# A change to a kernel

A Trainium2 kernel in Tile. Each change is traced through the code before it is run; then its result is given, and at the end why.

## The inputs

From the reference program:

~~~python
D_MODEL = 1024
BATCH = 1
SEQ = 256
DEPTH = 2
HEAD_DIM = 64
MIX_HEADS = 12
MIX_WIDTH = MIX_HEADS * HEAD_DIM
MEM_HEADS = 4
MEM_WIDTH = MEM_HEADS * HEAD_DIM
MEM_LEN = 256
CONV_WIDTH = 3
ROPE_DIM = HEAD_DIM // 4
ROPE_THETA = 500000.0
MOBA_BLOCK = 256
MOBA_TOPK = 3
MOBA_Q_CHUNK = 16
D_FF = 2816
N_EXPERTS = 8
TOP_K = 2
LN_EPS = 1e-5
N_A_LAYERS = DEPTH // 2
N_B_LAYERS = DEPTH - N_A_LAYERS
N_DENSE = (DEPTH + 1) // 2
N_MOE = DEPTH // 2
DEEPNORM_ALPHA = float((2 * DEPTH) ** 0.25)
DEEPNORM_BETA = float((8 * DEPTH) ** -0.25)
ATTN_SCALE = HEAD_DIM ** -0.5
kernel_name = 'hybrid_shortconv_moba_yoco_deepnorm_moe'
_drawn_inputs = setup_inputs
def setup_inputs(seed: int = 0) -> dict:
    key = jax.random.key(seed)
    ks = jax.random.split(key, 20)
    f32 = jnp.float32
    def nrm(k, shape, scale):
        return jax.random.normal(k, shape, f32) * scale
    x = nrm(ks[0], (BATCH, SEQ, D_MODEL), 1.0)
    mem = nrm(ks[1], (BATCH, MEM_LEN, D_MODEL), 1.0)
    offset = jax.random.randint(ks[2], (BATCH, 1), 0, 1024, dtype=jnp.int32)
    positions = offset + jnp.arange(SEQ, dtype=jnp.int32)[None, :]
    w_in_a = nrm(ks[3], (N_A_LAYERS, D_MODEL, 3 * MIX_WIDTH + MEM_WIDTH), D_MODEL ** -0.5)
    conv_a = nrm(ks[4], (N_A_LAYERS, CONV_WIDTH, MIX_WIDTH), CONV_WIDTH ** -0.5)
    w_q_b = nrm(ks[5], (N_B_LAYERS, D_MODEL, MIX_WIDTH + MEM_WIDTH), D_MODEL ** -0.5)
    w_kv_shared = nrm(ks[6], (D_MODEL, 2 * MIX_WIDTH), D_MODEL ** -0.5)
    w_mem_kv = nrm(ks[7], (DEPTH, D_MODEL, 2 * MEM_WIDTH), D_MODEL ** -0.5)
    w_o = nrm(ks[8], (DEPTH, MIX_WIDTH + MEM_WIDTH, D_MODEL), (MIX_WIDTH + MEM_WIDTH) ** -0.5 * DEEPNORM_BETA)
    ln1_g = 1.0 + nrm(ks[9], (DEPTH, D_MODEL), 0.02)
    ln1_b = nrm(ks[10], (DEPTH, D_MODEL), 0.02)
    ln2_g = 1.0 + nrm(ks[11], (DEPTH, D_MODEL), 0.02)
    ln2_b = nrm(ks[12], (DEPTH, D_MODEL), 0.02)
    w_gu_dense = nrm(ks[13], (N_DENSE, D_MODEL, 2 * D_FF), D_MODEL ** -0.5)
    w_down_dense = nrm(ks[14], (N_DENSE, D_FF, D_MODEL), D_FF ** -0.5 * DEEPNORM_BETA)
    w_router = nrm(ks[15], (N_MOE, D_MODEL, N_EXPERTS), D_MODEL ** -0.5)
    w_gu_moe = nrm(ks[16], (N_MOE, N_EXPERTS, D_MODEL, 2 * D_FF), D_MODEL ** -0.5)
    w_down_moe = nrm(ks[17], (N_MOE, N_EXPERTS, D_FF, D_MODEL), D_FF ** -0.5 * DEEPNORM_BETA)
    return {'x': x, 'mem': mem, 'positions': positions, 'w_in_a': w_in_a, 'conv_a': conv_a,
            'w_q_b': w_q_b, 'w_kv_shared': w_kv_shared, 'w_mem_kv': w_mem_kv, 'w_o': w_o,
            'ln1_g': ln1_g, 'ln1_b': ln1_b, 'ln2_g': ln2_g, 'ln2_b': ln2_b,
            'w_gu_dense': w_gu_dense, 'w_down_dense': w_down_dense, 'w_router': w_router,
            'w_gu_moe': w_gu_moe, 'w_down_moe': w_down_moe}
def setup_inputs(seed=0):
    import zlib
    import numpy as np
    out = dict(_drawn_inputs(seed))
    spreads = {}
    factors = {}
    for name, (base, spread) in spreads.items():
        noise = np.random.default_rng([zlib.crc32(name.encode()), seed]).standard_normal(out[name].shape)
        drawn = base * np.exp(spread * noise) if base else spread * noise
        out[name] = jnp.asarray(drawn.astype(out[name].dtype))
    for name, factor in factors.items():
        out[name] = (out[name] * factor).astype(out[name].dtype)
    return out
~~~

## The kernel

This version passes the check below. Parts that the changes do not touch are left out, as marked.

~~~python
from contextlib import ExitStack, contextmanager
import numpy as np
import concourse.bacc as _bacc
import concourse.bass as bass
import concourse.tile as tile
from concourse import mybir
from concourse._compat import with_exitstack
from concourse.bass_utils import run_bass_kernel_spmd
from concourse.masks import make_identity
F32 = mybir.dt.float32
F32R = mybir.dt.float32r
BF16 = mybir.dt.bfloat16
I32 = mybir.dt.int32
AF = mybir.ActivationFunctionType
OP = mybir.AluOpType
AX = mybir.AxisListType
P = 128
D = 1024
KT = 8
S = 256
TB = 2
HD = 64
MIX = 768
MEMW = 256
DFF = 2816
NF = DFF // P
NE = 8
PC = 2048
ALPHA = float(4 ** 0.25)
EPS = 1e-5
SCALE = 0.125
OFF = 1000.0
INV_FREQ = (1.0, 0.1939227432012558, 0.03760603070259094, 0.007292664609849453, 0.0014142135623842478,
            0.00027424818836152554, 5.3182957344688475e-05, 1.0313385246263351e-05)
@with_exitstack
def trunk_kernel(ctx: ExitStack, tc: tile.TileContext, x, mem, positions, w_in_a, conv_a, w_q_b,
# ... lines 37 to 40 left out
    const = ctx.enter_context(pool("const"))
    ring = ctx.enter_context(pool("ring"))
    res = ctx.enter_context(pool("res"))
    small = ctx.enter_context(pool("small"))
# ... lines 45 to 52 left out
    class Stream:
# ... lines 54 to 58 left out
        def add(self, *specs):
            self.specs += specs
        def slots(self, pool, tag, bufs):
            self.pools.append([pool, tag, bufs, 0])
        def load(self, limit=None):
# ... lines 64 to 71 left out
                raw = p[0].tile([P, PC], F32, name="raw", tag=p[1], bufs=p[2])
# ... lines 73 to 80 left out
        def high(self):
            raw, n, _ = self.raw[self.n_hi]
            hi = ring.tile([P, PC], F32R, name="hi", tag="hi", bufs=SPL)
            nc.scalar.copy(hi[:, :n], raw[:, :n])
            self.parts[self.n_hi] = [hi[:, :n].rearrange("p (a b) -> p a b", a=self.specs[self.n_hi][1][0])]
            self.n_hi += 1
        def low(self):
            raw, n, p = self.raw.pop(self.n_lo)
            lo = ring.tile([P, PC], F32R, name="lo", tag="lo", bufs=SPL)
            hi = self.parts[self.n_lo][0]
            v = lo[:, :n].rearrange("p (a b) -> p a b", a=hi.shape[1])
            nc.vector.tensor_sub(v, raw[:, :n].rearrange("p (a b) -> p a b", a=hi.shape[1]), hi)
            self.parts[self.n_lo].append(v)
            self.n_lo += 1
            p[3] -= 1
            self.load()
        def pump(self):
            while not self.held:
                if self.n_hi < min(self.n_dma, self.n_done + SPL):
                    self.high()
                    if self.n_lo < self.n_hi - LAG:
                        self.low()
                else:
                    return
        def get(self, n=1):
            got = []
            for _ in range(n):
                while self.n_hi <= self.n_got:
                    self.high()
                while self.n_lo <= self.n_got:
                    self.low()
                got.append(self.parts.pop(self.n_got))
                self.n_got += 1
            return got
        def done(self):
            self.n_done += 1
            self.pump()
        @contextmanager
        def hold(self):
            self.held = True
# ... lines 121 to 127 stand in the diff
        return w.rearrange("(k p) c -> p k c", p=P)
    def split(hi, lo, src):
        nc.scalar.copy(hi, src)
        nc.vector.tensor_sub(lo, src, hi)
    identf = const.tile([P, P], F32, name="identf")
# ... lines 133 to 136 left out
    xh = act.tile([P, KT, S], F32R, name="xh", tag="xh")
    xl = act.tile([P, KT, S], F32R, name="xl", tag="xl")
    def trans_split(src, hi, lo, tb, halves=(0, 1)):
        for h in halves:
            pt = bank()
            for i in range(4):
# ... lines 143 to 150 stand in the diff
            if i % every == every - 1 and tasks:
                t = tasks.pop(0)
                if t:
                    t()
        for t in tasks:
            if t:
                t()
        return v
    def prod_ws(n, nb, ah, al):
        v = bank2()[:, :nb * S].rearrange("p (i t) -> p i t", i=nb)
        kt = 0
        for _ in range(n):
            w_hi, w_lo = st.get()[0]
            for k in range(w_hi.shape[1]):
                for i in range(nb):
                    w_h, w_l = w_hi[:, k, i * P:(i + 1) * P], w_lo[:, k, i * P:(i + 1) * P]
                    mm(v[:, i], w_h, ah[:, kt], start=(kt == 0 and i % 2 == 0))
                    mm(v[:, i], w_h, al[:, kt], start=False)
                    mm(v[:, i], w_l, ah[:, kt], start=False)
                kt += 1
                if k + 1 < w_hi.shape[1]:
                    yield v
            st.done()
            yield v
    def prod_ts(dst, piece, ah, al, kt0=0, first=True, done=True):
        w_hi, w_lo = piece
        for k in range(w_hi.shape[1]):
            kt = kt0 + k
            for a, w in ((ah, w_hi), (ah, w_lo), (al, w_hi)):
                for j, d in enumerate(dst):
                    n = d.shape[-1]
                    mm(d, a(kt), w[:, k, j * 512:j * 512 + n], start=first)
                first = False
            if k + 1 < w_hi.shape[1]:
                yield
# ... lines 186 to 230 stand in the diff
        def scores(self):
            mx = small.tile([P, 2, 2], F32, name="sm_m", tag="sm_m", bufs=2)
            sm = small.tile([P, 2, 2], F32, name="sm_s", tag="sm_s", bufs=2)
            self.p = []
            ps = []
            for qb in range(2):
                nk = P * (qb + 1) if self.causal else S
                s = bank()[:, :2 * nk].rearrange("p (h k) -> p h k", h=2)
# ... lines 239 to 259 stand in the diff
                ps = bank()
                for qb in range(2):
                    for kb in range(2):
                        if self.causal and kb > qb:
                            continue
                        nc.tensor.transpose(ps[:, kb * S + qb * P:kb * S + (qb + 1) * P],
                                            self.p[qb][0][:, h, kb * P:(kb + 1) * P], identf)
# ... lines 267 to 278 stand in the diff
            for kb in range(2):
                q0 = kb * P if self.causal else 0
# ... lines 281 to 288 stand in the diff
            out.append((w[:, k:k + q, c0:c0 + n], (q, n)))
            k += q
        return out
    W_O_ORDER = ((0, 2, 6, 4), (6, 0, 2, 4))
    def wo_specs(l):
        return [(rows(w_o[l])[:, k:k + 2], (2, D)) for k in W_O_ORDER[l]]
    w_in, w_kv, w_q = rows(w_in_a[0]), rows(w_kv_shared), rows(w_q_b[0])
    wg = w_gu_dense[0].rearrange("(k p) (s f) -> p k s f", p=P, s=2)
    wd = rows(w_down_dense[0])
    NG = NF // 2
    TAIL = 3
# ... lines 300 to 306 stand in the diff
        return (wd[:, 2 * g:2 * g + 2], (2, D))
    for g in range(NG):
        st.add(*up_specs(g))
# ... lines 310 to 316 stand in the diff
    wgu = [w_gu_moe[0, e].rearrange("(k p) (s f) -> p k s f", p=P, s=2) for e in range(NE)]
    wdn = [rows(w_down_moe[0, e]) for e in range(NE)]
    STEPS = [(e, c) for e in range(NE) for c in range(len(CH))]
    def expert_up(e, c):
        f0, nf = CH[c]
        w, step = nf * P, PC // (2 * nf * P)
        return [(wgu[e][:, k:k + step, :, f0 * P:f0 * P + w], (step, 2, w)) for k in range(0, KT, step)]
    def expert_down(e, c):
        f0, nf = CH[c]
        return [(wdn[e][:, f0 + j:f0 + j + 2], (2, D)) for j in range(0, nf, 2)]
    def expert_specs():
        for i, s in enumerate(STEPS):
            st.add(*expert_up(*s))
            if i:
                st.add(*expert_down(*STEPS[i - 1]))
        st.add(*expert_down(*STEPS[-1]))
    expert_specs()
    st.load(1)
    xt = res.tile([P, TB, D], F32, name="xt", tag="xt", bufs=2)
# ... lines 336 to 348 stand in the diff
    km = act.tile([P, 2, 2, S], F32, name="km")
    vm = act.tile([P, 2, MEMW], F32, name="vm")
    conv = st_mem.enter_context(pool("conv"))
    cT = conv.tile([P, 6, S], F32, name="cT")
    zT = conv.tile([P, 6, S + 2], F32, name="zT")
    yT = cT
    cw = conv.tile([P, 18], F32, name="cw")
    memT_h = conv.tile([P, KT, S], F32R, name="memT_h")
    memT_l = conv.tile([P, KT, S], F32R, name="memT_l")
    cw_in = conv.tile([18, P], F32, name="cw_in")
    nc.gpsimd.dma_start(cw_in, conv_a[0].rearrange("k (b p) -> (k b) p", p=P))
# ... lines 360 to 366 stand in the diff
    ptc = bank()
    nc.tensor.transpose(ptc[:, :18], cw_in, identf[:18, :18])
    nc.vector.tensor_copy(cw, ptc[:, :18])
    v = last(prod_ws(2, 4, xh, xl))
    nc.scalar.copy(cT[:, 4:6], v[:, 0:2])
    nc.vector.tensor_tensor(zT[:, 0:2, 2:], cT[:, 0:2], v[:, 2:4], op=OP.mult)
    def conv_taps(i):
        nc.vector.tensor_scalar(yT[:, i], zT[:, i, 2:], cw[:, 12 + i:13 + i], None, op0=OP.mult)
# ... lines 375 to 377 left out
    turns = [lambda tb=tb, h=h: trans_split(mem_t[:, tb], memT_h, memT_l, tb, (h,))
             for h in range(2) for tb in range(TB)]
    v = last(prod_ws(2, 4, xh, xl), turns, every=2)
    for h in range(2):
        nc.vector.tensor_tensor(zT[:, 2 + 2 * h:4 + 2 * h, 2:], cT[:, 2 + 2 * h:4 + 2 * h],
                                v[:, 2 * h:2 * h + 2], op=OP.mult)
    v = last(prod_ws(1, 2, xh, xl), [lambda: conv_taps(0), None, lambda: conv_taps(1), None, lambda: conv_taps(2)])
    nc.scalar.copy(qm, v)
    def mem_keys(tasks=()):
# ... lines 387 to 399 stand in the diff
                     mh[:, 6 + i], ml[:, 6 + i]) for i in range(2)]
    mem_keys([lambda: conv_taps(3), None, lambda: conv_taps(4), None, lambda: conv_taps(5)])
# ... lines 402 to 414 stand in the diff
    gate_out(v, 4)
    st_att.close()
    def wo_dst():
        pt = bank2()
        return [pt[:, :512], pt[:, 512:]]
    def wo_prod(l, dst, pc, i, tb, done):
        k0 = W_O_ORDER[l][i]
        sl = slice(tb * P, (tb + 1) * P)
        last(prod_ts(dst, pc, lambda k: mh[:, k0 + k, sl], lambda k: ml[:, k0 + k, sl], first=(i == 0), done=done))
    x1 = res.tile([P, TB, D], F32, name="xt", tag="xt", bufs=2)
    pcs = st.get(4)
    for tb in range(TB):
        dst = wo_dst()
        for i in range(4):
# ... lines 429 to 437 stand in the diff
    hT = {}
    dn = [[bank(), bank()] for tb in range(TB)]
    def up(g):
        v = last(prod_ws(2, 4, xh, xl))
        sg = ffn.tile([P, 2, S], F32, name="sg", tag="sg", bufs=2)
        hh = ffn.tile([P, 2, S], F32R, name="hh", tag="hh", bufs=TAIL + 1)
        hl = ffn.tile([P, 2, S], F32R, name="hl", tag="hl", bufs=TAIL + 1)
        nc.scalar.activation(sg, v[:, 0:2], AF.Silu)
        nc.vector.tensor_tensor(sg, sg, v[:, 2:4], op=OP.mult)
        split(hh, hl, sg)
        hT[g] = (hh, hl)
    def down(g, pc, tb, done):
# ... lines 450 to 457 stand in the diff
                down(g - 1, pc, tb, tb == 1)
    pcs = st.get(TAIL)
    x2 = res.tile([P, TB, D], F32, name="xt", tag="xt", bufs=2)
    for tb in range(TB):
        for i in range(TAIL):
# ... lines 463 to 472 stand in the diff
    qT = att.tile([P, 6, S], F32, name="qT")
    nc.gpsimd.memset(kb[0:HD, :, 1, :], 0.0)
    nc.gpsimd.memset(kb[HD:P, :, 0, :], 0.0)
    identb = att.tile([P, P], BF16, name="identb")
    make_identity(nc, identb)
    maskb = att.tile([P, P], BF16, name="maskb")
# ... lines 479 to 512 stand in the diff
            yield from prod_ts([pt[:, 512:MIX] if i == 2 else pt[:, :512]], pc, lambda k: xh[:, k, sl],
                               lambda k: xl[:, k, sl], kt0=4 * (i % 2), first=(i != 1), done=done and tb == 1)
    def rope(pt, tb):
# ... lines 516 to 531 stand in the diff
        for i in range(n):
# ... lines 533 to 544 stand in the diff
    trans_split(x2[:, 0], xh, xl, 0)
    pcs = st.get(3)
    for tb in range(TB):
        if tb:
            trans_split(x2[:, 1], xh, xl, 1)
        pt = bank2()
        last(token_prod(pt, pcs, tb))
        kt[tb] = rope(pt, tb)
    v = last(prod_ws(1, 2, xh, xl), [None, turn_task(kt, 0, 0, 4, True), None, turn_task(kt, 0, 4, 2, True)])
    nc.scalar.copy(qm, v)
    units = mem_units(att)
# ... lines 556 to 558 left out
    pt = bank2()
# ... lines 560 to 562 left out
    pt = bank2()
# ... lines 564 to 568 left out
    def value_rows(tb, tasks):
        pt = bank2()
# ... lines 571 to 577 left out
    dst = [wo_dst(), wo_dst()]
# ... lines 579 to 596 left out
    wo_prod(1, dst[0], pcs[2], 2, 0, False)
    u[5].values()
    x3 = res.tile([P, TB, D], F32, name="xt", tag="xt", bufs=2)
    wo_prod(1, dst[0], pcs[3], 3, 0, False)
    layer_norm(x3[:, 0], x2[:, 0], dst[0], gb)
    wo_prod(1, dst[1], pcs[2], 2, 1, True)
    wo_prod(1, dst[1], pcs[3], 3, 1, False)
# ... lines 604 to 629 stand in the diff
    for tb in range(TB):
        xf = moe.tile([P, KT, P], F32, name="xf", tag="y", bufs=2)
        for h in range(2):
# ... lines 633 to 647 stand in the diff
    mx = rt("r_mx", [P, TB])
    pe, sel, rank, gates, slot = rt("r_p"), rt("r_sel"), rt("r_rank"), rt("r_gates"), rt("r_slot")
    g4, e4 = [moe.tile(T4, F32, name=n, tag="sT", bufs=3) for n in ("r_g4", "r_e4")]
# ... lines 651 to 672 stand in the diff
        nc.scalar.activation(pe, pe, AF.Exp)
        nc.vector.tensor_tensor(pe, pe, sel, op=OP.mult)
        nc.vector.tensor_reduce(mx, pe, axis=AX.X, op=OP.add)
        nc.vector.reciprocal(mx, mx)
        nc.vector.tensor_tensor(gates, pe, mx[:, :, None].to_broadcast(T3), op=OP.mult)
        nc.vector.tensor_reduce(cnt, ps[:, 2 * NE:3 * NE], axis=AX.X, op=OP.max)
        nc.vector.tensor_copy(cnti, cnt)
    acc = x3
    def experts(part):
        xg, oneh, turned, hts = {}, {}, {}, {}
# ... lines 683 to 693 stand in the diff
        def gather(e, k):
            so = oneh[e][0]
            ps = bank()
            for j, src in enumerate((xth, xtl)):
                for tb in range(TB):
# ... lines 699 to 715 stand in the diff
        def up(e, c, k0, k1):
            f0, nf = CH[c]
            g = xg[e]
            w = nf * P
            if k0 == 0:
                up.pt = bank2()
            step = PC // (2 * w)
            dst = [up.pt[:, 0:512]] + ([up.pt[:, 512:1024]] if nf == 4 else [])
            for k in range(k0, k1, step):
                last(prod_ts(dst, st.get()[0], lambda t: g[:, t, 0], lambda t: g[:, t, 1], kt0=k, first=(k == 0)))
                if tasks:
                    t = tasks.pop(0)
                    if t:
# ... lines 729 to 737 stand in the diff
            h = hts[e, c]
            ps = bank()
            for i in range(nf):
# ... lines 741 to 748 stand in the diff
            hh, hl = hts[e, c]
            if c == 0:
                down.y = [bank(), bank()]
            for j in range(0, nf, 2):
                last(prod_ts(down.y, st.get()[0], lambda t: hh[:, t], lambda t: hl[:, t], kt0=j,
                             first=(c == 0 and j == 0)))
# ... lines 755 to 779 stand in the diff
            for tb in range(TB):
                nc.vector.tensor_scalar(acc[:, tb], x3[:, tb], ALPHA, None, op0=OP.mult)
        for i, (e, c) in enumerate(STEPS):
            if e % 2 == 1 and e + 1 < NE and c == 1:
                tasks += gather_tasks(e + 1)
            up(e, c, 0, 4)
# ... lines 786 to 795 left out
        for t in tasks + scatter_tasks(STEPS[-1][0]):
            t()
    experts(0)
    n_max = nc.values_load(cnti[0:1, 0:1], min_val=0, max_val=S)
    with tc.If(n_max > P):
        expert_specs()
# ... lines 802 to 810 stand in the diff
    for name, a in inputs.items():
        a = np.ascontiguousarray(np.asarray(a))
        arrays[f"in_{name}_dram"] = a
        aps[name] = nc.dram_tensor(f"in_{name}_dram", a.shape, mybir.dt.from_np(a.dtype),
                                   kind="ExternalInput").ap()
    shape = tuple(np.shape(inputs["x"]))
# ... lines 817 to 821 left out
~~~

## The check

Each version is built for the chip and then run in the instruction-level simulator with its race detector on. The run must end, and the outputs must be finite and agree with the reference within bounds. A version can fail by a data race, a semaphore race, a deadlock, NaN or inf, wrong values, a read of memory that it has not written, or a refusal by the build. The simulator fills memory that was never written with NaN and refuses most reads of bytes that still belong to an earlier tile. Tile gives a tile its slot at its first write; tiles of one tag take their slots in the order in which the code first writes them, while other ready work may be reordered; a deadlock over slots is found when the kernel is built.

## Change 1, to the kernel above

~~~diff
--- before.py
+++ after.py
@@ -121,7 +121,7 @@
             yield
             self.held = False
             self.pump()
-    RAW, RAW2, SPL, LAG = 3, 4, 4, 1
+    RAW, RAW2, SPL, LAG = 3, 5, 4, 1
     st = Stream()
     st.slots(ring, "raw", RAW)
     def rows(w):
@@ -143,8 +143,7 @@
                 nc.tensor.transpose(pt[:, i * P:(i + 1) * P], src[:, (4 * h + i) * P:(4 * h + i + 1) * P],
                                     identf)
             ptv = pt.rearrange("p (a b) -> p a b", a=4)
-            if True:
-                split(hi[:, 4 * h:4 * h + 4, tb * P:(tb + 1) * P], lo[:, 4 * h:4 * h + 4, tb * P:(tb + 1) * P], ptv)
+            split(hi[:, 4 * h:4 * h + 4, tb * P:(tb + 1) * P], lo[:, 4 * h:4 * h + 4, tb * P:(tb + 1) * P], ptv)
     def last(gen, tasks=(), every=1):
         tasks, v = list(tasks), None
         for i, v in enumerate(gen):
@@ -186,45 +185,51 @@
         if done:
             st.done()
         yield
-    def newton_rsqrt(v):
-        y = small.tile([P, 1], F32, name="rs_y", tag="rs_y", bufs=2)
-        i = small.tile([P, 1], I32, name="rs_i", tag="rs_i", bufs=2)
-        u = small.tile([P, 1], F32, name="rs_u", tag="rs_u", bufs=2)
+    def rsqrt_scaled(v, n):
+        z = small.tile([P, n], F32, name="rs_z", tag="rs_z", bufs=2)
+        i = small.tile([P, n], I32, name="rs_i", tag="rs_i", bufs=2)
+        u = small.tile([P, n], F32, name="rs_u", tag="rs_u", bufs=2)
         nc.vector.tensor_scalar(i, v.bitcast(I32), 1, None, op0=OP.logical_shift_right)
-        nc.vector.tensor_scalar(y.bitcast(I32), i, -1.0, float(0x5f3759df), op0=OP.mult, op1=OP.add)
+        nc.vector.tensor_scalar(z.bitcast(I32), i, -1.0, float(0x5f3759df), op0=OP.mult, op1=OP.add)
+        c = 1.0
         for _ in range(3):
-            nc.vector.scalar_tensor_tensor(u, y, v, y, op0=OP.mult, op1=OP.mult)
-            nc.vector.tensor_scalar(u, u, -0.5, 1.5, op0=OP.mult, op1=OP.add)
-            nc.vector.tensor_tensor(y, y, u, op=OP.mult)
-        return y
-    def ln_vectors(g, b):
-        gt = res.tile([P, D], F32, name="ln_g")
-        bt = res.tile([P, D], F32, name="ln_b")
-        for t, v in ((gt, g), (bt, b)):
-            nc.gpsimd.dma_start(t, bass.AP(tensor=v.tensor, offset=v.offset, ap=[[0, P], [1, D]]))
-        return gt, bt
+            if n == 1:
+                nc.vector.scalar_tensor_tensor(u, z, v, z, op0=OP.mult, op1=OP.mult)
+            else:
+                nc.vector.tensor_tensor(u, z, v, op=OP.mult)
+                nc.vector.tensor_tensor(u, u, z, op=OP.mult)
+            nc.vector.scalar_tensor_tensor(z, u, 3.0 / (c * c), z, op0=OP.subtract, op1=OP.mult)
+            c = -0.5 * c ** 3
+        return z
+    RS = -0.5 * 0.0625 ** 3
+    def ln_vectors(pool, g, b, tag="ln_gb", **k):
+        t = pool.tile([P, 2, D], F32, name="ln_gb", tag=tag, **k)
+        for i, v in enumerate((g, b)):
+            nc.gpsimd.dma_start(t[:, i], bass.AP(tensor=v.tensor, offset=v.offset, ap=[[0, P], [1, D]]))
+        nc.gpsimd.tensor_scalar(t[:, 0], t[:, 0], RS, None, op0=OP.mult)
+        return t
+    def ln_sums(dst, old, add):
+        stats = small.tile([P, 2, 6], F32, name="ln_st", tag="ln_st", bufs=2)
+        for h in range(2):
+            sl = slice(h * 512, (h + 1) * 512)
+            if add is not None:
+                nc.vector.scalar_tensor_tensor(dst[:, sl], old[:, sl], ALPHA, add[h], op0=OP.mult, op1=OP.add)
+            nc.vector.bn_stats(stats[:, h], dst[:, sl])
+        return stats
+    def ln_scale(mv, n):
+        v = small.tile([P, n], F32, name="ln_v", tag="ln_v", bufs=2)
+        nc.vector.tensor_scalar(v, mv[:, :, 1], EPS, None, op0=OP.add)
+        return rsqrt_scaled(v, n)
+    def ln_apply(dst, h, mean, z, gb):
+        sl = slice(h * 512, (h + 1) * 512)
+        nc.vector.scalar_tensor_tensor(dst[:, sl], dst[:, sl], mean, gb[:, 0, sl], op0=OP.subtract, op1=OP.mult)
+        nc.vector.scalar_tensor_tensor(dst[:, sl], dst[:, sl], z, gb[:, 1, sl], op0=OP.mult, op1=OP.add)
     def layer_norm(dst, old, add, gb):
-        if True:
-            st = small.tile([P, 2, 6], F32, name="ln_st", tag="ln_st", bufs=2)
-            for h in range(2):
-                sl = slice(h * 512, (h + 1) * 512)
-                if add is not None:
-                    nc.vector.scalar_tensor_tensor(dst[:, sl], old[:, sl], ALPHA, add[h], op0=OP.mult, op1=OP.add)
-                    t = dst
-                else:
-                    t = old
-                nc.vector.bn_stats(st[:, h], t[:, sl])
-            mv = small.tile([P, 2], F32, name="ln_mv", tag="ln_mv", bufs=2)
-            nc.vector.bn_aggr(mv, st)
-            v = small.tile([P, 1], F32, name="ln_v", tag="ln_v", bufs=2)
-            nc.vector.tensor_scalar(v, mv[:, 1:2], EPS, None, op0=OP.add)
-            r = newton_rsqrt(v)
-            for h in range(2):
-                sl = slice(h * 512, (h + 1) * 512)
-                nc.vector.scalar_tensor_tensor(dst[:, sl], t[:, sl], mv[:, 0:1], gb[0][:, sl],
-                                               op0=OP.subtract, op1=OP.mult)
-                nc.vector.scalar_tensor_tensor(dst[:, sl], dst[:, sl], r, gb[1][:, sl],
-                                               op0=OP.mult, op1=OP.add)
+        mv = small.tile([P, 1, 2], F32, name="ln_mv", tag="ln_mv", bufs=2)
+        nc.vector.bn_aggr(mv[:, 0], ln_sums(dst, old, add))
+        z = ln_scale(mv, 1)
+        for h in range(2):
+            ln_apply(dst, h, mv[:, 0, 0:1], z, gb)
     class Unit:
         def __init__(self, pool, q, k, v, causal, oh, ol):
             self.pool, self.q, self.k, self.v, self.causal, self.oh, self.ol = pool, q, k, v, causal, oh, ol
@@ -239,21 +244,19 @@
                 mm(s, self.q[:, qb * P:(qb + 1) * P], self.k[:, :, :nk], start=True)
                 if self.causal:
                     mm(s[:, :, nk - P:nk], identb, maskb[:, None, :].to_broadcast([P, 2, P]), start=False)
-                if True:
-                    nc.vector.tensor_reduce(mx[:, qb], s, axis=AX.X, op=OP.max)
+                nc.vector.tensor_reduce(mx[:, qb], s, axis=AX.X, op=OP.max)
                 ps.append((s, nk))
-            if True:
-                nc.vector.tensor_scalar(mx, mx, -SCALE, None, op0=OP.mult)
-                for qb, (s, nk) in enumerate(ps):
-                    p = self.pool.tile([P, 2, S], F32, name="prob", tag="prob", bufs=4)
-                    for h in range(2):
-                        nc.scalar.activation(p[:, h, :nk], s[:, h], AF.Exp, bias=mx[:, qb, h:h + 1], scale=SCALE,
-                                             accum_out=sm[:, qb, h:h + 1])
-                    self.p.append((p, nk))
-                nc.vector.reciprocal(sm, sm)
-                for qb, (p, nk) in enumerate(self.p):
-                    for h in range(2):
-                        nc.vector.tensor_scalar(p[:, h, :nk], p[:, h, :nk], sm[:, qb, h:h + 1], None, op0=OP.mult)
+            nc.vector.tensor_scalar(mx, mx, -SCALE, None, op0=OP.mult)
+            for qb, (s, nk) in enumerate(ps):
+                p = self.pool.tile([P, 2, S], F32, name="prob", tag="prob", bufs=4)
+                for h in range(2):
+                    nc.scalar.activation(p[:, h, :nk], s[:, h], AF.Exp, bias=mx[:, qb, h:h + 1], scale=SCALE,
+                                         accum_out=sm[:, qb, h:h + 1])
+                self.p.append((p, nk))
+            nc.vector.reciprocal(sm, sm)
+            for qb, (p, nk) in enumerate(self.p):
+                for h in range(2):
+                    nc.vector.tensor_scalar(p[:, h, :nk], p[:, h, :nk], sm[:, qb, h:h + 1], None, op0=OP.mult)
         def transp(self):
             self.pt = []
             for h in range(2):
@@ -267,12 +270,11 @@
                 t = self.pool.tile([P, 2, S], F32, name="probT", tag="probT", bufs=4)
                 tf = t.rearrange("p k q -> p (k q)")
                 e = nc.scalar.copy if h == 0 else nc.vector.tensor_copy
-                if True:
-                    if self.causal:
-                        e(t[:, 0], ps[:, 0:S])
-                        e(t[:, 1, P:], ps[:, S + P:])
-                    else:
-                        e(tf, ps)
+                if self.causal:
+                    e(t[:, 0], ps[:, 0:S])
+                    e(t[:, 1, P:], ps[:, S + P:])
+                else:
+                    e(tf, ps)
                 self.pt.append(t)
         def values(self):
             ps = bank()
@@ -281,8 +283,7 @@
                 for h in range(2):
                     mm(ps[h * HD:(h + 1) * HD, q0:S], self.v[kb][:, h * HD:(h + 1) * HD],
                        self.pt[h][:, kb, q0:], start=(kb == 0))
-            if True:
-                split(self.oh, self.ol, ps[:, :S])
+            split(self.oh, self.ol, ps[:, :S])
     def cols(w, c0, n, ks=None):
         out, k = [], 0
         for q in ks or [PC // n] * (KT * n // PC):
@@ -300,7 +301,8 @@
     wm = [rows(w_mem_kv[l]) for l in range(2)]
     st.add(*cols(w_in, MIX, 512, (1, 1, 2, 2, 2)), *cols(w_in, MIX + 512, 512), *cols(w_in, MIX + 1024, 512))
     st.add(*cols(w_in, 3 * MIX, MEMW), *cols(wm[0], 0, MEMW), *cols(wm[0], MEMW, MEMW))
-    st.add(*cols(w_in, 0, 512), *cols(w_in, 512, 256), *wo_specs(0), *cols(wm[1], 0, MEMW))
+    st.add(*cols(w_in, 0, 512), *cols(w_in, 512, 256), *wo_specs(0), *cols(wm[1], 0, MEMW),
+           *cols(wm[1], MEMW, MEMW))
     def up_specs(g):
         return [(wg[:, 4 * i:4 * i + 4, :, g * 256:(g + 1) * 256], (4, 2, 256)) for i in range(2)]
     def down_spec(g):
@@ -310,7 +312,7 @@
         if 0 < g <= NG - TAIL:
             st.add(down_spec(g - 1))
     st.add(*[down_spec(g) for g in range(NG - TAIL, NG)])
-    st.add(*cols(wm[1], MEMW, MEMW), *cols(w_kv, 0, 512), *cols(w_kv, 512, 256))
+    st.add(*cols(w_kv, 0, 512), *cols(w_kv, 512, 256))
     st.add(*cols(w_q, MIX, MEMW), *cols(w_q, 0, 512), *cols(w_q, 512, 256))
     st.add(*cols(w_kv, MIX, 512), *cols(w_kv, MIX + 512, 256), *wo_specs(1))
     CH = [(0, 4), (4, 4), (8, 4), (12, 4), (16, 4), (20, 2)]
@@ -336,13 +338,15 @@
     for tb in range(TB):
         nc.sync.dma_start(xt[:, tb], x[0, tb * P:(tb + 1) * P])
     st.load()
-    st.pump()
+    st.high()
+    st.low()
     mem_t = res.tile([P, TB, D], F32, name="xt", tag="xt", bufs=2)
     for tb in range(TB):
         nc.scalar.dma_start(mem_t[:, tb], mem[0, tb * P:(tb + 1) * P])
     for h in range(2):
         for tb in range(TB):
             trans_split(xt[:, tb], xh, xl, tb, (h,))
+    st.pump()
     mh = act.tile([P, KT, S], F32R, name="mh")
     ml = act.tile([P, KT, S], F32R, name="ml")
     qm = act.tile([P, 2, S], F32, name="qm")
@@ -360,7 +364,23 @@
     nc.gpsimd.memset(zT[:, :, 0:2], 0.0)
     nc.gpsimd.memset(km[0:HD, :, 1, :], 0.0)
     nc.gpsimd.memset(km[HD:P, :, 0, :], 0.0)
-    gb = ln_vectors(ln1_g[0], ln1_b[0])
+    gb = ln_vectors(act, ln1_g[0], ln1_b[0])
+    wr = const.tile([P, KT, NE], F32, name="wr")
+    nc.gpsimd.dma_start(wr, rows(w_router[0]))
+    iota = const.tile([P, 2, P], F32, name="iota")
+    nc.gpsimd.iota(iota, pattern=[[P, 2], [1, P]], base=-int(OFF), channel_multiplier=0,
+                   allow_small_or_imprecise_dtypes=True)
+    ones = const.tile([P, P], F32, name="ones")
+    nc.gpsimd.memset(ones, 1.0)
+    before = const.tile([P, P], F32, name="before")
+    nc.gpsimd.affine_select(before, ones, pattern=[[1, P]], compare_op=OP.is_gt, fill=0.0, base=0,
+                            channel_multiplier=-1)
+    lower = const.tile([P, TB, NE, NE], F32, name="lower")
+    nc.gpsimd.memset(lower, 1.0)
+    nc.gpsimd.affine_select(lower, lower, pattern=[[0, TB], [1, NE], [-1, NE]], compare_op=OP.is_gt, fill=0.0,
+                            base=0, channel_multiplier=0)
+    posi = const.tile([P, TB], I32, name="posi")
+    nc.gpsimd.dma_start(posi, positions[0].rearrange("(t p) -> p t", p=P))
     v = last(prod_ws(5, 4, xh, xl))
     for h in range(2):
         nc.scalar.copy(cT[:, 2 * h:2 * h + 2], v[:, 2 * h:2 * h + 2])
@@ -387,13 +407,13 @@
         v = last(prod_ws(1, 2, memT_h, memT_l), tasks)
         nc.scalar.copy(km[0:HD, :, 0, :], v[0:HD])
         nc.scalar.copy(km[HD:P, :, 1, :], v[HD:P])
-    def mem_values(tasks=()):
+    def mem_values(tasks=(), tasks2=()):
         pv = bank()
         pc = st.get()[0]
         for mb in range(2):
             sl = slice(mb * P, (mb + 1) * P)
             last(prod_ts([pv[:, mb * MEMW:(mb + 1) * MEMW]], pc, lambda k: memT_h[:, k, sl],
-                         lambda k: memT_l[:, k, sl], done=mb == 1), () if mb else tasks)
+                         lambda k: memT_l[:, k, sl], done=mb == 1), tasks2 if mb else tasks)
         nc.scalar.copy(vm.rearrange("p a b -> p (a b)"), pv)
     def mem_units(pool):
         return [Unit(pool, qm[:, i], km[:, i], [vm[:, kb, i * P:(i + 1) * P] for kb in range(2)], False,
@@ -402,13 +422,13 @@
     st_att = ExitStack()
     att = st_att.enter_context(pool("att0"))
     units = mem_units(att)
-    mem_values([None, units[0].scores, None, None, units[1].scores])
+    mem_values(tasks2=[None, units[0].scores, None, None, units[1].scores])
     def gate_out(v, i0):
         for h in range(v.shape[1] // 2):
             sl = slice(i0 + 2 * h, i0 + 2 * h + 2)
             nc.vector.tensor_tensor(yT[:, sl], yT[:, sl], v[:, 2 * h:2 * h + 2], op=OP.mult)
             split(mh[:, sl], ml[:, sl], yT[:, sl])
-    v = last(prod_ws(2, 4, xh, xl), [None, None, units[0].transp, None, units[1].transp, None, units[0].values,
+    v = last(prod_ws(2, 4, xh, xl), [None, None, None, units[0].transp, None, units[1].transp, units[0].values,
                                      units[1].values])
     gate_out(v, 0)
     v = last(prod_ws(1, 2, xh, xl))
@@ -429,9 +449,10 @@
             wo_prod(0, dst, pcs[i], i, tb, tb == 1 and i < 3)
         layer_norm(x1[:, tb], xt[:, tb], dst, gb)
     st.done()
-    gb = ln_vectors(ln2_g[0], ln2_b[0])
+    gb = ln_vectors(act, ln2_g[0], ln2_b[0])
     trans_split(x1[:, 0], xh, xl, 0)
     mem_keys()
+    mem_values()
     trans_split(x1[:, 1], xh, xl, 1)
     st_ffn = ExitStack()
     ffn = st_ffn.enter_context(pool("ffn"))
@@ -450,8 +471,37 @@
         hh, hl = hT[g]
         sl = slice(tb * P, (tb + 1) * P)
         last(prod_ts(dn[tb], pc, lambda k: hh[:, k, sl], lambda k: hl[:, k, sl], first=(g == 0), done=done))
+    posf = const.tile([P, TB], F32, name="posf")
+    cs = const.tile([P, TB, 2, 8], F32, name="cs")
+    sn = const.tile([P, TB, 2, 8], F32, name="sn")
+    ang = const.tile([P, TB, 8], F32, name="ang")
+    red = const.tile([P, TB, 8], F32, name="red")
+    def rope_tables():
+        nc.vector.tensor_copy(posf, posi)
+        for i, f in enumerate(INV_FREQ):
+            nc.vector.tensor_scalar(ang[:, :, i], posf, f, None, op0=OP.mult)
+        two_pi = 2.0 * np.pi
+        c1 = float(np.round(two_pi * 2 ** 8) / 2 ** 8)
+        c2 = float(np.round((two_pi - c1) * 2 ** 20) / 2 ** 20)
+        c3 = float(np.float32(two_pi - c1 - c2))
+        magic = float(1.5 * 2 ** 23)
+        limit = 3.1415925
+        for m in (4096.0, 1.0):
+            nc.vector.tensor_scalar(red, ang, float(1.0 / (two_pi * m)), magic, op0=OP.mult, op1=OP.add)
+            nc.vector.tensor_scalar(red, red, magic, None, op0=OP.subtract)
+            for c in (c1, c2, c3):
+                nc.vector.scalar_tensor_tensor(ang, red, -c * m, ang, op0=OP.mult, op1=OP.add)
+        nc.vector.tensor_scalar(ang, ang, limit, -limit, op0=OP.min, op1=OP.max)
+        nc.scalar.activation(sn[:, :, 1], ang, AF.Sin)
+        nc.vector.tensor_scalar(sn[:, :, 0], sn[:, :, 1], -1.0, None, op0=OP.mult)
+        nc.vector.scalar_tensor_tensor(red, ang, -1.0, ang, op0=OP.mult, op1=OP.max)
+        nc.vector.tensor_scalar(red, red, -1.0, float(np.pi / 2), op0=OP.mult, op1=OP.add)
+        nc.scalar.activation(cs[:, :, 0], red, AF.Sin)
+        nc.vector.tensor_copy(cs[:, :, 1], cs[:, :, 0])
     for g in range(NG):
         up(g)
+        if g == 2:
+            rope_tables()
         if 0 < g <= NG - TAIL:
             pc = st.get()[0]
             for tb in range(TB):
@@ -463,10 +513,9 @@
             down(NG - TAIL + i, pcs[i], tb, tb == 1 and i < TAIL - 1)
         layer_norm(x2[:, tb], x1[:, tb], dn[tb], gb)
     st.done()
-    mem_values()
     st_ffn.close()
     st_mem.close()
-    gb = ln_vectors(ln1_g[1], ln1_b[1])
+    gb = ln_vectors(act, ln1_g[1], ln1_b[1])
     att = st_att.enter_context(pool("att1"))
     kb = att.tile([P, 6, 2, S], F32, name="kb")
     vb = att.tile([P, 2, MIX], F32, name="vb")
@@ -479,34 +528,6 @@
     nc.gpsimd.memset(maskb, 0.0)
     nc.gpsimd.affine_select(maskb, maskb, pattern=[[-1, P]], compare_op=OP.is_ge, fill=-1e30, base=0,
                             channel_multiplier=1)
-    posi = att.tile([P, TB], I32, name="posi")
-    nc.gpsimd.dma_start(posi, positions[0].rearrange("(t p) -> p t", p=P))
-    posf = att.tile([P, TB], F32, name="posf")
-    nc.vector.tensor_copy(posf, posi)
-    cs = att.tile([P, TB, 2, 8], F32, name="cs")
-    sn = att.tile([P, TB, 2, 8], F32, name="sn")
-    ang = att.tile([P, TB, 8], F32, name="ang")
-    red = att.tile([P, TB, 8], F32, name="red")
-    for i, f in enumerate(INV_FREQ):
-        nc.vector.tensor_scalar(ang[:, :, i], posf, f, None, op0=OP.mult)
-    two_pi = 2.0 * np.pi
-    c1 = float(np.round(two_pi * 2 ** 8) / 2 ** 8)
-    c2 = float(np.round((two_pi - c1) * 2 ** 20) / 2 ** 20)
-    c3 = float(np.float32(two_pi - c1 - c2))
-    magic = float(1.5 * 2 ** 23)
-    limit = 3.1415925
-    for m in (4096.0, 1.0):
-        nc.vector.tensor_scalar(red, ang, float(1.0 / (two_pi * m)), magic, op0=OP.mult, op1=OP.add)
-        nc.vector.tensor_scalar(red, red, magic, None, op0=OP.subtract)
-        for c in (c1, c2, c3):
-            nc.vector.scalar_tensor_tensor(ang, red, -c * m, ang, op0=OP.mult, op1=OP.add)
-    nc.vector.tensor_scalar(ang, ang, limit, -limit, op0=OP.min, op1=OP.max)
-    nc.scalar.activation(sn[:, :, 1], ang, AF.Sin)
-    nc.vector.tensor_scalar(sn[:, :, 0], sn[:, :, 1], -1.0, None, op0=OP.mult)
-    nc.vector.scalar_tensor_tensor(red, ang, -1.0, ang, op0=OP.mult, op1=OP.max)
-    nc.vector.tensor_scalar(red, red, -1.0, float(np.pi / 2), op0=OP.mult, op1=OP.add)
-    nc.scalar.activation(cs[:, :, 0], red, AF.Sin)
-    nc.vector.tensor_copy(cs[:, :, 1], cs[:, :, 0])
     def token_prod(pt, pcs, tb, done=True):
         sl = slice(tb * P, (tb + 1) * P)
         for i, pc in enumerate(pcs):
@@ -516,16 +537,15 @@
         t = att.tile([P, 12, HD], F32, name="roped", tag="roped", bufs=2)
         a = att.tile([P, 12, 2, 8], F32, name="rot")
         tf = t.rearrange("p h d -> p (h d)")
-        if True:
-            nc.scalar.copy(tf[:, :512], pt[:, :512])
-            nc.scalar.copy(tf[:, 512:], pt[:, 512:MIX])
-            for s in range(2):
-                nc.vector.tensor_tensor(a[:, :, s], t[:, :, 8 * (1 - s):8 * (1 - s) + 8],
-                                        sn[:, tb, s][:, None, :].to_broadcast([P, 12, 8]), op=OP.mult)
-            nc.vector.tensor_tensor(t[:, :, 0:16], t[:, :, 0:16],
-                                    cs[:, tb].rearrange("p a b -> p (a b)")[:, None, :].to_broadcast([P, 12, 16]),
-                                    op=OP.mult)
-            nc.vector.tensor_tensor(t[:, :, 0:16], t[:, :, 0:16], a.rearrange("p h a b -> p h (a b)"), op=OP.add)
+        nc.scalar.copy(tf[:, :512], pt[:, :512])
+        nc.scalar.copy(tf[:, 512:], pt[:, 512:MIX])
+        for s in range(2):
+            nc.vector.tensor_tensor(a[:, :, s], t[:, :, 8 * (1 - s):8 * (1 - s) + 8],
+                                    sn[:, tb, s][:, None, :].to_broadcast([P, 12, 8]), op=OP.mult)
+        nc.vector.tensor_tensor(t[:, :, 0:16], t[:, :, 0:16],
+                                cs[:, tb].rearrange("p a b -> p (a b)")[:, None, :].to_broadcast([P, 12, 16]),
+                                op=OP.mult)
+        nc.vector.tensor_tensor(t[:, :, 0:16], t[:, :, 0:16], a.rearrange("p h a b -> p h (a b)"), op=OP.add)
         return tf
     def turn_heads(t, tb, i0, n, keys):
         ps = bank()
@@ -533,12 +553,11 @@
             nc.tensor.transpose(ps[:, i * P:(i + 1) * P], t[:, (i0 + i) * P:(i0 + i + 1) * P], identf)
         v = ps[:, :n * P].rearrange("p (i t) -> p i t", i=n)
         sl = slice(tb * P, (tb + 1) * P)
-        if True:
-            if keys:
-                nc.vector.tensor_copy(kb[0:HD, i0:i0 + n, 0, sl], v[0:HD])
-                nc.scalar.copy(kb[HD:P, i0:i0 + n, 1, sl], v[HD:P])
-            else:
-                nc.scalar.copy(qT[:, i0:i0 + n, sl], v)
+        if keys:
+            nc.vector.tensor_copy(kb[0:HD, i0:i0 + n, 0, sl], v[0:HD])
+            nc.scalar.copy(kb[HD:P, i0:i0 + n, 1, sl], v[HD:P])
+        else:
+            nc.scalar.copy(qT[:, i0:i0 + n, sl], v)
     def turn_task(store, tb, i0, n, keys):
         return lambda: turn_heads(store[tb], tb, i0, n, keys)
     kt, qt = {}, {}
@@ -604,26 +623,10 @@
     layer_norm(x3[:, 1], x2[:, 1], dst[1], gb)
     st_att.close()
     st1.close()
-    gb = ln_vectors(ln2_g[1], ln2_b[1])
     moe = ctx.enter_context(pool("moe"))
     st.slots(moe, "raw2", RAW2)
     st.load()
-    st.held = True
-    st.done()
-    wr = moe.tile([P, KT, NE], F32, name="wr")
-    nc.gpsimd.dma_start(wr, rows(w_router[0]))
-    iota = moe.tile([P, 2, P], F32, name="iota")
-    nc.gpsimd.iota(iota, pattern=[[P, 2], [1, P]], base=-int(OFF), channel_multiplier=0,
-                   allow_small_or_imprecise_dtypes=True)
-    ones = moe.tile([P, P], F32, name="ones")
-    nc.gpsimd.memset(ones, 1.0)
-    before = moe.tile([P, P], F32, name="before")
-    nc.gpsimd.affine_select(before, ones, pattern=[[1, P]], compare_op=OP.is_gt, fill=0.0, base=0,
-                            channel_multiplier=-1)
-    lower = moe.tile([P, TB, NE, NE], F32, name="lower")
-    nc.gpsimd.memset(lower, 1.0)
-    nc.gpsimd.affine_select(lower, lower, pattern=[[0, TB], [1, NE], [-1, NE]], compare_op=OP.is_gt, fill=0.0,
-                            base=0, channel_multiplier=0)
+    st.n_done += 1
     xth = moe.tile([P, TB, D], F32R, name="xth")
     xtl = res.tile([P, TB, D], F32R, name="xtl", tag="xt", bufs=2)
     lg = moe.tile([P, TB, NE], F32, name="lg")
@@ -633,15 +636,17 @@
             pt = bank()
             for i in range(4):
                 nc.tensor.transpose(pt[:, i * P:(i + 1) * P], x3[:, tb, (4 * h + i) * P:(4 * h + i + 1) * P], identf)
-            if True:
-                (nc.scalar.copy if h else nc.vector.tensor_copy)(
-                    xf[:, 4 * h:4 * h + 4], pt.rearrange("p (a b) -> p a b", a=4))
+            (nc.vector.tensor_copy if tb and h else nc.scalar.copy)(
+                xf[:, 4 * h:4 * h + 4], pt.rearrange("p (a b) -> p a b", a=4))
         ps = bank()
         for k in range(KT):
             mm(ps[:, :NE], xf[:, k], wr[:, k], start=(k == 0), stop=(k == KT - 1))
-        if True:
-            nc.vector.tensor_copy(lg[:, tb], ps[:, :NE])
-        split(xth[:, tb], xtl[:, tb], x3[:, tb])
+        nc.scalar.copy(xth[:, tb], x3[:, tb])
+        if tb == 0:
+            st.high()
+            st.high()
+        nc.vector.tensor_sub(xtl[:, tb], x3[:, tb], xth[:, tb])
+        nc.vector.tensor_copy(lg[:, tb], ps[:, :NE])
     T3 = [P, TB, NE]
     T4 = [P, TB, NE, NE]
     rt = lambda n, s=T3: moe.tile(s, F32, name=n)
@@ -651,22 +656,20 @@
     cnt = rt("r_cnt", [P, 1])
     cnti = moe.tile([P, 1], I32, name="r_cnti")
     other, own = lg[:, :, None, :].to_broadcast(T4), lg[:, :, :, None].to_broadcast(T4)
-    if True:
-        nc.vector.tensor_tensor(g4, other, own, op=OP.is_gt)
-        nc.vector.tensor_tensor(e4, other, own, op=OP.is_equal)
-        nc.vector.tensor_tensor(e4, e4, lower, op=OP.mult)
-        nc.vector.tensor_tensor(g4, g4, e4, op=OP.add)
-        nc.vector.tensor_reduce(rank, g4, axis=AX.X, op=OP.add)
-        nc.vector.tensor_scalar(sel, rank, 2.0, None, op0=OP.is_lt)
+    nc.vector.tensor_tensor(g4, other, own, op=OP.is_gt)
+    nc.vector.tensor_tensor(e4, other, own, op=OP.is_equal)
+    nc.vector.tensor_tensor(e4, e4, lower, op=OP.mult)
+    nc.vector.tensor_tensor(g4, g4, e4, op=OP.add)
+    nc.vector.tensor_reduce(rank, g4, axis=AX.X, op=OP.add)
+    nc.vector.tensor_scalar(sel, rank, 2.0, None, op0=OP.is_lt)
     ps = bank()
     mm(ps[:, 0:NE], before, sel[:, 0], start=True)
     mm(ps[:, NE:2 * NE], ones, sel[:, 0], start=False)
     mm(ps[:, NE:2 * NE], before, sel[:, 1], start=False)
     mm(ps[:, 2 * NE:3 * NE], ones, sel[:, 0], start=False)
     mm(ps[:, 2 * NE:3 * NE], ones, sel[:, 1], start=False)
-    if True:
-        nc.vector.scalar_tensor_tensor(slot, sel, -OFF, ps[:, :2 * NE].rearrange("p (t e) -> p t e", t=TB),
-                                       op0=OP.mult, op1=OP.add)
+    nc.vector.scalar_tensor_tensor(slot, sel, -OFF, ps[:, :2 * NE].rearrange("p (t e) -> p t e", t=TB),
+                                   op0=OP.mult, op1=OP.add)
     def router_gates():
         nc.vector.tensor_reduce(mx, lg, axis=AX.X, op=OP.max)
         nc.vector.tensor_tensor(pe, lg, mx[:, :, None].to_broadcast(T3), op=OP.subtract)
@@ -683,11 +686,10 @@
         tasks = []
         def one_hots(e):
             so = moe.tile([P, TB, 2, P], F32R, name="so", tag="so", bufs=2)
-            if True:
-                for tb in range(TB):
-                    for i in range(2):
-                        nc.vector.tensor_scalar(so[:, tb, i], iota[:, part], slot[:, tb, e + i:e + i + 1], None,
-                                                op0=OP.is_equal)
+            for tb in range(TB):
+                for i in range(2):
+                    nc.vector.tensor_scalar(so[:, tb, i], iota[:, part], slot[:, tb, e + i:e + i + 1], None,
+                                            op0=OP.is_equal)
             for i in range(2):
                 oneh[e + i] = (so, i)
                 xg[e + i] = moe.tile([P, KT, 2, P], F32R, name="xg", tag="xg", bufs=3)
@@ -699,17 +701,15 @@
                     mm(ps[:, j * 256:(j + 1) * 256], src[:, tb, k * P:(k + 1) * P],
                        so[:, tb].rearrange("p e s -> p (e s)"), start=(j == 0 and tb == 0))
             v = ps.rearrange("p (j e s) -> p j e s", j=2, e=2)
-            if True:
-                nc.scalar.copy(xg[e][:, k], v[:, :, 0])
-                nc.vector.tensor_copy(xg[e + 1][:, k], v[:, :, 1])
+            nc.scalar.copy(xg[e][:, k], v[:, :, 0])
+            nc.vector.tensor_copy(xg[e + 1][:, k], v[:, :, 1])
         def turn_hot(e):
             so, i = oneh[e]
             ps = bank()
             for tb in range(TB):
                 nc.tensor.transpose(ps[:, tb * P:(tb + 1) * P], so[:, tb, i].bitcast(F32), identf)
             turned[e] = moe.tile([P, TB, P], F32R, name="sT", tag="sT", bufs=3)
-            if True:
-                nc.scalar.copy(turned[e].rearrange("p t s -> p (t s)"), ps[:, :TB * P])
+            nc.scalar.copy(turned[e].rearrange("p t s -> p (t s)"), ps[:, :TB * P])
         def gather_tasks(e):
             return ([lambda: one_hots(e)] + [lambda k=k: gather(e, k) for k in range(KT)] +
                     [lambda: turn_hot(e), lambda: turn_hot(e + 1)])
@@ -729,9 +729,8 @@
                         t()
             if k1 == KT:
                 h = moe.tile([P, 512], F32, name="h", tag="h", bufs=2)
-                if True:
-                    nc.scalar.activation(h[:, :w], up.pt[:, :w], AF.Silu)
-                    nc.vector.tensor_tensor(h[:, :w], h[:, :w], up.pt[:, w:2 * w], op=OP.mult)
+                nc.scalar.activation(h[:, :w], up.pt[:, :w], AF.Silu)
+                nc.vector.tensor_tensor(h[:, :w], h[:, :w], up.pt[:, w:2 * w], op=OP.mult)
                 hts[e, c] = h
         def turn(e, c):
             f0, nf = CH[c]
@@ -741,8 +740,7 @@
                 nc.tensor.transpose(ps[:, i * P:(i + 1) * P], h[:, i * P:(i + 1) * P], identf)
             hh = moe.tile([P, 4, P], F32R, name="hh", tag="hh", bufs=2)
             hl = moe.tile([P, 4, P], F32R, name="hl", tag="hl", bufs=2)
-            if True:
-                split(hh[:, :nf], hl[:, :nf], ps[:, :nf * P].rearrange("p (i t) -> p i t", i=nf))
+            split(hh[:, :nf], hl[:, :nf], ps[:, :nf * P].rearrange("p (i t) -> p i t", i=nf))
             hts[e, c] = (hh, hl)
         def down(e, c):
             f0, nf = CH[c]
@@ -755,25 +753,22 @@
         def rows_split(y):
             yh = moe.tile([P, D], F32R, name="yh", tag="y", bufs=2)
             yl = moe.tile([P, D], F32R, name="yl", tag="y", bufs=2)
-            if True:
-                for h in range(2):
-                    sl = slice(h * 512, (h + 1) * 512)
-                    split(yh[:, sl], yl[:, sl], y[h])
+            for h in range(2):
+                sl = slice(h * 512, (h + 1) * 512)
+                split(yh[:, sl], yl[:, sl], y[h])
             return yh, yl
         def scatter(e, yh, yl, tb, h):
             sl = slice(h * 512, (h + 1) * 512)
             ps = bank()
             mm(ps, turned[e][:, tb], yh[:, sl], start=True)
             mm(ps, turned[e][:, tb], yl[:, sl], start=False)
-            if True:
-                nc.vector.scalar_tensor_tensor(acc[:, tb, sl], ps, gates[:, tb, e:e + 1], acc[:, tb, sl],
-                                               op0=OP.mult, op1=OP.add)
+            nc.vector.scalar_tensor_tensor(acc[:, tb, sl], ps, gates[:, tb, e:e + 1], acc[:, tb, sl],
+                                           op0=OP.mult, op1=OP.add)
         def scatter_tasks(e):
             y = rows_split(down.y)
             return [lambda tb=tb, h=h: scatter(e, *y, tb, h) for tb in range(TB) for h in range(2)]
         for t in gather_tasks(0):
             t()
-        st.held = False
         st.pump()
         if part == 0:
             router_gates()
@@ -802,9 +797,15 @@
         st.load()
         st.pump()
         experts(1)
+    gb = ln_vectors(moe, ln2_g[1], ln2_b[1], tag="xg", bufs=3)
+    mv = small.tile([P, TB, 2], F32, name="ln_mv2")
     for tb in range(TB):
-        layer_norm(acc[:, tb], acc[:, tb], None, gb)
-        nc.sync.dma_start(out[0, tb * P:(tb + 1) * P], acc[:, tb])
+        nc.vector.bn_aggr(mv[:, tb], ln_sums(acc[:, tb], None, None))
+    z = ln_scale(mv, TB)
+    for tb in range(TB):
+        for h in range(2):
+            ln_apply(acc[:, tb], h, mv[:, tb, 0:1], z[:, tb:tb + 1], gb)
+            nc.sync.dma_start(out[0, tb * P:(tb + 1) * P, h * 512:(h + 1) * 512], acc[:, tb, h * 512:(h + 1) * 512])
 def kernel(**inputs):
     nc = _bacc.Bacc("TRN2", target_bir_lowering=False, num_devices=1)
     arrays, aps = {}, {}
~~~

### Trace

1. The diff in order:
- RAW2 4→5 (`raw2`, 8192 B a slot).
- `if True:` wrappers go in `trans_split`, `scores`, `transp`, `values`, `rope`, `turn_heads` and the expert helpers.
- `newton_rsqrt` becomes `rsqrt_scaled(v, n)`; gamma is multiplied by RS; `gb` is one [P,2,D] tile.
- The `wm[1]` values piece moves before the up specs.
- The opening pump becomes `high`/`low`, with pump after the transposes.
- Router constants and `posi` move to `const`.
- `mem_values` gets `tasks2`; the att0 tasks shift.
- Layer 1 `mem_values` runs before the FFN.
- `rope_tables()` runs at g == 2.
- Held/done becomes `st.n_done += 1` plus two `st.high()`.
- `xf`, `xth`, `xtl`, `lg` copies are reordered.
- The final norm has n = 2, `gb` in tag `xg`, and four output DMAs.

2. Newton algebra. With y = c·z, y(1.5 − 0.5·v·y²) = −0.5c³·z·(v·z² − 3/c²). The code forms `(u - 3/(c*c)) * z`, then c = −0.5c³. Trips: c = 1 (constant 3), −0.5 (constant 12), 0.0625 (constant 768), final −0.5·0.0625³. RS is exactly that. `ln_apply` gives (x−mean)·(g·RS)·z + b, and RS·z = y. For n = 2, z·v then ·z gives the same u. The values agree.

3. Shapes. `mv[:, :, 1]` is [P,n], matching `v`. `mv[:, 0, 0:1]` and `z[:, tb:tb+1]` are [P,1] pointer scalars. All sit in SBUF from partition 0, so quadrants agree. The gamma scaling on `nc.gpsimd` touches SBUF only.

4. `gb` life. In `act` each new `ln_gb` follows the `layer_norm` calls reading the old one: x1 norms, then ln2_g[0]; x2 norms, then ln1_g[1]; x3 norms precede `st1.close()`. Does `act` close there? Its opening line is left out. If it stayed open, at least 40 KiB more would sit beside the sum of step 5, and the passing version would not have fitted. So it closes, and the last `gb` is in `moe`. Its 2·1024·4 = 8192 B equals an `xg` slot (8·2·128·4). Its first write takes a slot whose `xg` readers come earlier in code, inside the If or before it; Tile's tracking supplies the wait.

5. Space in the MoE phase, slots rounded to 32 B, default bufs taken as 1.
- `ring`: 24576 + 32768 + 32768 = 90112. `res`: 16384.
- `const`: identf 512, wr 256, iota 1024, ones 512, before 512, lower 512, posi and posf 64, cs and sn 256, ang and red 128: 3776.
- `small`: sm 128, rs 192, ln_st 128, ln_mv 64, ln_v 64, ln_mv2 32: 608.
- `moe`: raw2 40960, xth 8192, y 8192, xg 24576, so 4096, sT 3072, h 4096, hh and hl 8192, lg 64, router 320 + 96: 101856.
Sum 212736; the Trainium skill's SBUF page gives 224 − 16 = about 208 KiB usable. It is narrowly under. The passing version by the same count was 212256 (8 KiB moved from `res` to raw2, about 480 B new). Left-out lines might hold more; the printed tiles fit.

6. Space in the FFN phase: ring 90112, res 16384, act 40960 + 8192, conv 29344, ffn 20480, const 3776, small about 608: 209856. Under the limit. Attention 1 needs 48384 in place of conv and ffn, so less.

7. Stream order. After `wo_specs(0)` come the keys piece and then the values piece, one of 8 k-rows each. Consumers: `pcs = st.get(4)`, `mem_keys()`, `mem_values()`, then `up(0)`. These match. The tail now goes from downs to w_kv, and the old `mem_values()` there is gone. Done counts: the values piece is done once, at mb == 1.

8. Moved `mem_values`. It overwrites `vm`, read earlier by layer 0 `values`; this is one tile, so the write waits for those readers. `memT_h/l` are still open. Its bank is allocated before `dn`, and the copy to `vm` frees it. This helps bank pressure.

9. att0 tasks. `prod_ts` yields 8 times at mb = 1: scores at i = 1 and 4, reading written `km`, `qm`. The following `prod_ws(2,4)` yields 8 times; its list has 8 entries: transp at 3 and 5, values at 6 and 7. `vm` was copied before. Scores, transp, values keep their order for each unit.

10. Opening. `high()` uses raw[0], loaded by `load(1)`; `low()` makes n_lo = 1 and reloads. The later pump starts at n_hi = 1: high→2, no low (1 < 1 false); high→3, low. Indices stay consistent.

11. The two forced highs. Could they exceed four `hi` slots? Let N be the pieces finished. If the w_o pieces each count done without a hold, three dones give n_hi = N+3, n_lo = N+2, n_dma = N+5. The raws exist. The first high writes piece N+3, filling four slots. The second, piece N+4, needs piece N's slot, whose readers are in `up(0,0)`. Is that a cycle? `up(0,0)` needs hi and lo of N (both written), `xg`, `xth`, `xtl` and `slot`. None reads hi of N+4. Tile fixes first-write order within the tag; unless the kernel fixes ScalarE's order, other ready ACT work may pass the waiting copy. No circular dependency, at most a late copy. The done flags of pieces 0 and 1 are in left-out lines. Afterwards pump's test n_hi < n_done + 4 is simply false until more dones; `get` finds the highs present, and `low` for N+4 follows its high.

12. Router reorder. `ps` stays held until `lg` is copied; `xth` is written before `xtl` subtracts it. `xtl` takes the `xt` slot of x2, whose last reader is the x3 norm. All rewrites are ordered by tile deps.

13. Rope tables. `posi` is loaded before; `posf`, `ang`, `red`, `sn`, `cs` are fully written at g == 2, before `rope`. The ops are those removed from att1, and they need no PSUM. Should Sin between Silus need table loads, the ScalarE page says the back end inserts loads before every activation that needs one.

14. Router constants in `const`: `ones` is set before `before`, `lower` before its select, and `wr`, `iota` before their first reads in the router. Same names. Apart from `layer_norm` and the `xf` copy, whose engine choice changes, the de-indented blocks have unchanged bodies.

15. Output. Each half's DMA follows both `ln_apply` writes of that half; `mv` is written for both tb before `ln_scale`. The halves cover all 1024 columns.

16. Weighing: no certain fault appears. The riskiest new access is the second forced `st.high()`, closed by `n_lo` already covering piece N, so nothing early needs piece N+4; a slot deadlock is the residual chance. Next is the thin SBUF margin, resting on left-out lines. Values should agree by step 2. A pass is expected.

Verdict before the run: it passes the check (chance of passing: 80 in 100).

### Result

The version deadlocked.

~~~text
DeadlockException: Deadlock detected!
Tile hi_4128 (needed by I-4129, InstTensorCopy from kernel.py::84) is waiting for a slot of tag 'hi' (without tag= or offset=, a tile's tag is its name) of pool 'ring' (bufs=4); all of that tag's slots are held by hi_3848, hi_3943, hi_4039, hi_4126.
Tile raw_4293 (needed by I-4294, InstDMACopy from kernel.py::76) is waiting for a slot of tag 'raw' (without tag= or offset=, a tile's tag is its name) of pool 'ring' (bufs=3); all of that tag's slots are held by raw_3852, raw_3947, raw_4043.
If the tiles on a line above must be live at the same time, raise bufs= for their tag or give some of them another tag.
  line 819, in kernel: with tile.TileContext(nc) as tc:
~~~

## Trying a fix

`hi_4128` waits for a `hi` slot; `hi_3848`, `hi_3943`, `hi_4039` and `hi_4126` hold all four. With N expert pieces' predecessors finished, these are likely N to N+3, so the first forced `st.high()` fills the last slot and the second, piece N+4, needs piece N's. Piece N is released only by `up(0, 0)`, which needs `xg`, whose scalar copies follow the waiting scalar copy in the code. Step 11 counted on them passing it; the build shows they did not. `raw_4293`, kept out by `raw_3852`, `raw_3947` and `raw_4043`, is a later load behind the same stall. The second `st.high()` set it off. The bound in `pump`, `self.n_done + SPL`, allows only one high here. Dropping the second keeps the early high; a fifth buffer would not fit the space.

~~~diff
--- before.py
+++ after.py
@@ -645,5 +645,4 @@
         if tb == 0:
             st.high()
-            st.high()
         nc.vector.tensor_sub(xtl[:, tb], x3[:, tb], xth[:, tb])
         nc.vector.tensor_copy(lg[:, tb], ps[:, :NE])
~~~

Piece N+3 takes the slot of the last `w_o` piece, whose matmuls precede the router, so the copy waits for nothing later. Piece N+4 is made by `pump` after the first piece of `up(0, 0)` is done. `low` then trails `high` by two, but `get` still makes every part it hands out. No space is added. The thin SBUF margin and any fault hidden by the build's stop remain the risks. Chance of passing: 82 in 100.

The patched version passed the check.

The pass confirms that the second forced high brings on the deadlock; the patch was not run on a chip. It cures the fault and gives up that one early high; the printed code shows no like call to mend. "the build shows they did not" overreads the message, which names the waiting copy, I-4129, but no copy stalled behind it. The piece numbers rest on left-out done flags.

## Why change 1 failed

What decides is that the tag has SPL = 4 buffers, so a high needs no slot of an unfinished piece only while `self.n_hi < self.n_done + SPL`, as `pump` tests; the second forced high skips the test and asks for a fifth slot. Before the change `st.held = True` stood ahead of `st.done()`, so no high ran until the bounded `pump` after the gather. That later ScalarE copies stay behind the waiting one is the likely edge, not one that the message names.

On a chip. The build stops while the instructions are being ordered, so no program exists and nothing reaches a chip.

The trace in hindsight. Step 11 is the wrong one. It reached the exact place: "The second high, piece N+4, needs piece N's slot, whose readers are in `up(0,0)`". It then closed with "other ready ACT work may pass the waiting copy. No circular dependency". That does not hold here: the later `xth` and `xg` copies on ScalarE likely stay behind the waiting copy. The step listed both as needs of `up(0,0)` but never set beside them that `nc.scalar.copy` writes `xth` and `xg` of expert 0, on the waiting copy's engine.

The printed code showed the excess before the run: the step's own n_hi = N+3 leaves room for one high under the limit in `pump`. Step 16 named the slot deadlock as residual, yet gave it too little weight. Its reason, "nothing early needs piece N+4", looks at who reads the new tile; the danger lay in what the waiting copy itself can hold up before piece N's readers run.

To carry over. When a prefetch call bypasses a bounded pump, count its live tiles against `bufs` at that point. If one more tile waits for a slot whose readers come later in code, check whether those readers depend on later work of the waiting instruction's own engine, or on a later tile of the same tag, before calling the wait harmless.
